# Pre-norm mean of squares at the junctions: where the two tile halves are added, and the matmuls and semaphore counts that follow

A Trainium2 kernel in raw Bass, reviewed for correctness before it was run.

## The reference

~~~python
import math
import jax, jax.numpy as jnp
from jax import lax
import numpy as np
D_MODEL = 1024
BATCH = 1
SEQ = 256
DEPTH = 2
CHUNK = 64
N_MIXERS = 4
Q_BLOCK = 128
EPS = 1e-6
GMLP_CHUNK = 128
GMLP_WIDTH = 1024
GMLP_GROUPS = 8
GMLP_GROUP_DIM = GMLP_WIDTH // GMLP_GROUPS
DIFF_HEADS = 8
DIFF_HEAD_DIM = 64
DIFF_V_DIM = 2 * DIFF_HEAD_DIM
FOX_HEADS = 16
FOX_HEAD_DIM = 64
RNN_WIDTH = 1280
RNN_BLOCKS = 16
RNN_BLOCK_DIM = RNN_WIDTH // RNN_BLOCKS
RNN_CONV = 4
RGLRU_C = 8.0
D_FF = 2816
FFN_CONV = 3
REL_BUCKETS = 32
REL_MAX_DIST = 128
N_A = (DEPTH - 0 + N_MIXERS - 1) // N_MIXERS
N_B = (DEPTH - 1 + N_MIXERS - 1) // N_MIXERS
N_C = (DEPTH - 2 + N_MIXERS - 1) // N_MIXERS
N_D = (DEPTH - 3 + N_MIXERS - 1) // N_MIXERS
def rmsnorm(x, g):
    xf = x.astype(jnp.float32)
    y = xf * lax.rsqrt(jnp.mean(xf * xf, axis=-1, keepdims=True) + EPS)
    return (y * g.astype(jnp.float32)).astype(x.dtype)
def layernorm(x, g, b):
    xf = x.astype(jnp.float32)
    mu = jnp.mean(xf, axis=-1, keepdims=True)
    var = jnp.mean(jnp.square(xf - mu), axis=-1, keepdims=True)
    y = (xf - mu) * lax.rsqrt(var + EPS)
    return (y * g.astype(jnp.float32) + b.astype(jnp.float32)).astype(x.dtype)
def causal_dwconv(x, w, b):
    K, C = w.shape
    y = lax.conv_general_dilated(x, w[:, None, :].astype(x.dtype), window_strides=(1,),
                                 padding=[(K - 1, 0)], dimension_numbers=('NWC', 'WIO', 'NWC'),
                                 feature_group_count=C)
    return y + b.astype(x.dtype)
def chunk_mask(qpos, kpos):
    return (kpos[None, :] // CHUNK) <= (qpos[:, None] // CHUNK)
def t5_bucket(rel):
    half = REL_BUCKETS // 2
    max_exact = half // 2
    n = jnp.abs(rel)
    ret = jnp.where(rel > 0, half, 0)
    nf = jnp.maximum(n, 1).astype(jnp.float32)
    large = max_exact + (jnp.log(nf / max_exact) / math.log(REL_MAX_DIST / max_exact)
                         * (half - max_exact)).astype(jnp.int32)
    large = jnp.minimum(large, half - 1)
    return ret + jnp.where(n < max_exact, n, large)
def gmlp_mixer(x, w_in, ln_g, ln_b, w_s, b_s, w_out):
    B, S, _ = x.shape
    z = jax.nn.gelu(x @ w_in)
    u, v = z[..., :GMLP_WIDTH], z[..., GMLP_WIDTH:]
    v = layernorm(v, ln_g, ln_b)
    v = v.reshape(B, S // GMLP_CHUNK, GMLP_CHUNK, GMLP_GROUPS, GMLP_GROUP_DIM)
    p = jnp.arange(GMLP_CHUNK)
    mask = (p[None, :] // CHUNK) <= (p[:, None] // CHUNK)
    ws = jnp.where(mask[None], w_s, jnp.zeros((), w_s.dtype))
    v = jnp.einsum('gpq,bnqgc->bnpgc', ws, v) + b_s.T[None, None, :, :, None]
    return (u * v.reshape(B, S, GMLP_WIDTH)) @ w_out
def diff_attention(x, w_in, lam, sub_g, w_out, rel_bias, lambda_init):
    B, S, _ = x.shape
    H, d = DIFF_HEADS, DIFF_HEAD_DIM
    hq = H * 2 * d
    qkv = x @ w_in
    q = qkv[..., :hq].reshape(B, S, H, 2, d).transpose(0, 2, 1, 3, 4)
    k = qkv[..., hq:2 * hq].reshape(B, S, H, 2, d).transpose(0, 2, 1, 3, 4)
    v = qkv[..., 2 * hq:].reshape(B, S, H, DIFF_V_DIM).transpose(0, 2, 1, 3)
    lamf = lam.astype(jnp.float32)
    lam_full = jnp.exp(jnp.sum(lamf[0] * lamf[1])) - jnp.exp(jnp.sum(lamf[2] * lamf[3])) + lambda_init
    scale = d ** -0.5
    outs = []
    for q0 in range(0, S, Q_BLOCK):
        end = q0 + Q_BLOCK
        qpos = q0 + jnp.arange(Q_BLOCK)
        kpos = jnp.arange(end)
        bias = rel_bias[t5_bucket(kpos[None, :] - qpos[:, None])].astype(jnp.float32).transpose(2, 0, 1)
        s = jnp.einsum('bhqid,bhkid->ibhqk', q[:, :, q0:end], k[:, :, :end]).astype(jnp.float32) * scale + bias
        s = jnp.where(chunk_mask(qpos, kpos), s, -jnp.inf)
        p = jax.nn.softmax(s, axis=-1)
        attn = (p[0] - lam_full * p[1]).astype(v.dtype)
        outs.append(jnp.einsum('bhqk,bhkd->bhqd', attn, v[:, :, :end]))
    o = jnp.concatenate(outs, axis=2)
    o = rmsnorm(o, sub_g) * (1.0 - lambda_init)
    return o.transpose(0, 2, 1, 3).reshape(B, S, H * DIFF_V_DIM) @ w_out
def forgetting_attention(x, w_in, b_f, w_out):
    B, S, _ = x.shape
    H, d = FOX_HEADS, FOX_HEAD_DIM
    hd = H * d
    proj = x @ w_in
    q = proj[..., :hd].reshape(B, S, H, d).transpose(0, 2, 1, 3)
    k = proj[..., hd:2 * hd].reshape(B, S, H, d).transpose(0, 2, 1, 3)
    v = proj[..., 2 * hd:3 * hd].reshape(B, S, H, d).transpose(0, 2, 1, 3)
    f_logit = proj[..., 3 * hd:].astype(jnp.float32) + b_f.astype(jnp.float32)
    cum = jnp.cumsum(jax.nn.log_sigmoid(f_logit), axis=1).transpose(0, 2, 1)
    scale = d ** -0.5
    outs = []
    for q0 in range(0, S, Q_BLOCK):
        end = q0 + Q_BLOCK
        qpos = q0 + jnp.arange(Q_BLOCK)
        kpos = jnp.arange(end)
        decay = cum[:, :, q0:end, None] - cum[:, :, None, :end]
        s = jnp.einsum('bhqd,bhkd->bhqk', q[:, :, q0:end], k[:, :, :end]).astype(jnp.float32) * scale + decay
        s = jnp.where(kpos[None, :] <= qpos[:, None], s, -jnp.inf)
        p = jax.nn.softmax(s, axis=-1).astype(v.dtype)
        outs.append(jnp.einsum('bhqk,bhkd->bhqd', p, v[:, :, :end]))
    o = jnp.concatenate(outs, axis=2)
    return o.transpose(0, 2, 1, 3).reshape(B, S, hd) @ w_out
def _linear_recurrence_combine(left, right):
    a1, b1 = left
    a2, b2 = right
    return (a1 * a2, a2 * b1 + b2)
def rglru_block(x, w_in, conv_w, conv_b, w_r, b_r, w_i, b_i, lam, w_out):
    B, S, _ = x.shape
    z = x @ w_in
    gate, xr = z[..., :RNN_WIDTH], z[..., RNN_WIDTH:]
    xr = causal_dwconv(xr, conv_w, conv_b).astype(jnp.float32)
    xb = xr.reshape(B, S, RNN_BLOCKS, RNN_BLOCK_DIM)
    r = jax.nn.sigmoid(jnp.einsum('bsnc,ncd->bsnd', xb, w_r.astype(jnp.float32)).reshape(B, S, RNN_WIDTH)
                       + b_r.astype(jnp.float32))
    i = jax.nn.sigmoid(jnp.einsum('bsnc,ncd->bsnd', xb, w_i.astype(jnp.float32)).reshape(B, S, RNN_WIDTH)
                       + b_i.astype(jnp.float32))
    log_a = -RGLRU_C * r * jax.nn.softplus(-lam.astype(jnp.float32))
    a = jnp.exp(log_a)
    u = jnp.sqrt(-jnp.expm1(2.0 * log_a)) * (i * xr)
    _, h = lax.associative_scan(_linear_recurrence_combine, (a, u), axis=1)
    y = h.astype(x.dtype) * jax.nn.gelu(gate)
    return y @ w_out
def conv_ffn(x, w_up, conv_w, conv_b, w_down):
    h = causal_dwconv(x @ w_up, conv_w, conv_b)
    g, u = h[..., :D_FF], h[..., D_FF:]
    return (jax.nn.gelu(g) * u) @ w_down
def first_inputs(seed: int = 0) -> dict:
    key = jax.random.key(seed)
    ks = jax.random.split(key, 32)
    f32 = jnp.float32
    def nrm(i, shape, scale):
        return scale * jax.random.normal(ks[i], shape, f32)
    D = D_MODEL
    a8 = jax.random.uniform(ks[28], (N_D, RNN_WIDTH), f32, 0.9, 0.999)
    a_base = a8 ** (1.0 / RGLRU_C)
    return {
        "x": nrm(0, (BATCH, SEQ, D), 1.0),
        "norm_g": 1.0 + nrm(1, (DEPTH, 4, D), 0.1),
        "ffn_w_up": nrm(2, (DEPTH, D, 2 * D_FF), D ** -0.5),
        "ffn_conv_w": nrm(3, (DEPTH, FFN_CONV, 2 * D_FF), FFN_CONV ** -0.5),
        "ffn_conv_b": nrm(4, (DEPTH, 2 * D_FF), 0.01),
        "ffn_w_down": nrm(5, (DEPTH, D_FF, D), D_FF ** -0.5),
        "rel_bias": nrm(6, (REL_BUCKETS, DIFF_HEADS), 0.5),
        "a_w_in": nrm(7, (N_A, D, 2 * GMLP_WIDTH), D ** -0.5),
        "a_ln_g": 1.0 + nrm(8, (N_A, GMLP_WIDTH), 0.1),
        "a_ln_b": nrm(9, (N_A, GMLP_WIDTH), 0.05),
        "a_w_s": nrm(10, (N_A, GMLP_GROUPS, GMLP_CHUNK, GMLP_CHUNK), GMLP_CHUNK ** -0.5),
        "a_b_s": 1.0 + nrm(11, (N_A, GMLP_GROUPS, GMLP_CHUNK), 0.1),
        "a_w_out": nrm(12, (N_A, GMLP_WIDTH, D), GMLP_WIDTH ** -0.5),
        "b_w_in": nrm(13, (N_B, D, 3 * DIFF_HEADS * DIFF_V_DIM), D ** -0.5),
        "b_lam": nrm(14, (N_B, 4, DIFF_HEAD_DIM), 0.1),
        "b_sub_g": 1.0 + nrm(15, (N_B, DIFF_V_DIM), 0.1),
        "b_w_out": nrm(16, (N_B, DIFF_HEADS * DIFF_V_DIM, D), (DIFF_HEADS * DIFF_V_DIM) ** -0.5),
        "c_w_in": nrm(17, (N_C, D, 3 * FOX_HEADS * FOX_HEAD_DIM + FOX_HEADS), D ** -0.5),
        "c_b_f": jax.random.uniform(ks[18], (N_C, FOX_HEADS), f32, 3.0, 6.0),
        "c_w_out": nrm(19, (N_C, FOX_HEADS * FOX_HEAD_DIM, D), (FOX_HEADS * FOX_HEAD_DIM) ** -0.5),
        "d_w_in": nrm(20, (N_D, D, 2 * RNN_WIDTH), D ** -0.5),
        "d_conv_w": nrm(21, (N_D, RNN_CONV, RNN_WIDTH), RNN_CONV ** -0.5),
        "d_conv_b": nrm(22, (N_D, RNN_WIDTH), 0.01),
        "d_w_r": nrm(23, (N_D, RNN_BLOCKS, RNN_BLOCK_DIM, RNN_BLOCK_DIM), RNN_BLOCK_DIM ** -0.5),
        "d_b_r": nrm(24, (N_D, RNN_WIDTH), 0.05),
        "d_w_i": nrm(25, (N_D, RNN_BLOCKS, RNN_BLOCK_DIM, RNN_BLOCK_DIM), RNN_BLOCK_DIM ** -0.5),
        "d_b_i": nrm(26, (N_D, RNN_WIDTH), 0.05),
        "d_lam": jnp.log(a_base) - jnp.log1p(-a_base),
        "d_w_out": nrm(27, (N_D, RNN_WIDTH, D), RNN_WIDTH ** -0.5),
    }
def first_block(x, norm_g, ffn_w_up, ffn_conv_w, ffn_conv_b, ffn_w_down, rel_bias,
              a_w_in, a_ln_g, a_ln_b, a_w_s, a_b_s, a_w_out,
              b_w_in, b_lam, b_sub_g, b_w_out,
              c_w_in, c_b_f, c_w_out,
              d_w_in, d_conv_w, d_conv_b, d_w_r, d_b_r, d_w_i, d_b_i, d_lam, d_w_out):
    h = x
    for layer in range(DEPTH):
        m = layer % N_MIXERS
        j = layer // N_MIXERS
        y = rmsnorm(h, norm_g[layer, 0])
        if m == 0:
            y = gmlp_mixer(y, a_w_in[j], a_ln_g[j], a_ln_b[j], a_w_s[j], a_b_s[j], a_w_out[j])
        elif m == 1:
            lambda_init = 0.8 - 0.6 * math.exp(-0.3 * layer)
            y = diff_attention(y, b_w_in[j], b_lam[j], b_sub_g[j], b_w_out[j], rel_bias, lambda_init)
        elif m == 2:
            y = forgetting_attention(y, c_w_in[j], c_b_f[j], c_w_out[j])
        else:
            y = rglru_block(y, d_w_in[j], d_conv_w[j], d_conv_b[j], d_w_r[j], d_b_r[j],
                            d_w_i[j], d_b_i[j], d_lam[j], d_w_out[j])
        h = h + rmsnorm(y, norm_g[layer, 1])
        y = rmsnorm(h, norm_g[layer, 2])
        y = conv_ffn(y, ffn_w_up[layer], ffn_conv_w[layer], ffn_conv_b[layer], ffn_w_down[layer])
        h = h + rmsnorm(y, norm_g[layer, 3])
    return h
N_A_2 = DEPTH // 2
N_B_2 = DEPTH - N_A_2
POOL_WINDOWS = (2, 4, 8, 16)
POOL_GROUPS = len(POOL_WINDOWS)
GC = D_MODEL // POOL_GROUPS
N_HEADS = 16
HEAD_DIM = D_MODEL // N_HEADS
D_FF_2 = 4 * D_MODEL
def rms_norm(x, g):
    xf = x.astype(jnp.float32)
    y = xf * lax.rsqrt(jnp.mean(xf * xf, axis=-1, keepdims=True) + EPS)
    return (y * g.astype(jnp.float32)).astype(x.dtype)
def pool_mixer(h, w_grp, scale):
    B, S, D = h.shape
    hf = h.astype(jnp.float32)
    cp = jnp.concatenate([jnp.zeros((B, 1, D), jnp.float32), lax.cumsum(hf, axis=1)], axis=1)
    pos = jnp.arange(S, dtype=jnp.int32)
    outs = []
    for g, w in enumerate(POOL_WINDOWS):
        sl = slice(g * GC, (g + 1) * GC)
        upper = cp[:, 1:, sl]
        lower = jnp.concatenate([jnp.zeros((B, w - 1, GC), jnp.float32), cp[:, :S + 1 - w, sl]], axis=1)
        count = jnp.minimum(pos + 1, w).astype(jnp.float32)[None, :, None]
        outs.append((upper - lower) / count - hf[:, :, sl])
    y = jnp.stack(outs, axis=2)
    y = jnp.einsum('bsgc,gcd->bsgd', y, w_grp.astype(jnp.float32)).reshape(B, S, D)
    return (y * scale.astype(jnp.float32)).astype(h.dtype)
def stick_breaking_attention(q, k, v):
    S = q.shape[2]
    inv_sqrt_d = 1.0 / float(np.sqrt(HEAD_DIM))
    outs = []
    for i in range(S // Q_BLOCK):
        kv_len = (i + 1) * Q_BLOCK
        q_blk = q[:, :, i * Q_BLOCK:kv_len]
        k_blk = k[:, :, :kv_len]
        v_blk = v[:, :, :kv_len]
        z = jnp.einsum('bhqd,bhkd->bhqk', q_blk, k_blk,
                       preferred_element_type=jnp.float32) * inv_sqrt_d
        t_idx = i * Q_BLOCK + jnp.arange(Q_BLOCK, dtype=jnp.int32)[:, None]
        s_idx = jnp.arange(kv_len, dtype=jnp.int32)[None, :]
        mask = s_idx < t_idx
        log1m = jnp.where(mask, -jax.nn.softplus(z), 0.0)
        excl = lax.cumsum(log1m, axis=3, reverse=True) - log1m
        a = jnp.where(mask, jnp.exp(jax.nn.log_sigmoid(z) + excl), 0.0)
        outs.append(jnp.einsum('bhqk,bhkd->bhqd', a, v_blk.astype(jnp.float32)))
    return jnp.concatenate(outs, axis=2).astype(q.dtype)
def sq_relu_mlp(h, w_up, w_down):
    u = jnp.matmul(h, w_up)
    return jnp.matmul(jnp.square(jax.nn.relu(u)), w_down)
def second_inputs(seed: int = 0) -> dict:
    key = jax.random.key(seed)
    ks = jax.random.split(key, 16)
    D, HD = D_MODEL, N_HEADS * HEAD_DIM
    nrm = lambda k, shape, fan_in: jax.random.normal(k, shape, jnp.float32) * (fan_in ** -0.5)
    gain = lambda k, shape: 1.0 + 0.05 * jax.random.normal(k, shape, jnp.float32)
    return {
        "x": jax.random.normal(ks[0], (BATCH, SEQ, D), jnp.float32),
        "pool_w": nrm(ks[1], (N_A_2, POOL_GROUPS, GC, GC), GC),
        "pool_scale": 0.5 + jax.random.uniform(ks[2], (N_A_2, D), jnp.float32),
        "w_q": nrm(ks[3], (N_B_2, D, HD), D),
        "w_kv": nrm(ks[4], (D, 2 * HD), D),
        "kv_norm_g": gain(ks[5], (D,)),
        "w_o": nrm(ks[6], (N_B_2, HD, D), HD),
        "w_up": nrm(ks[7], (DEPTH, D, D_FF_2), D),
        "w_down": nrm(ks[8], (DEPTH, D_FF_2, D), D_FF_2),
        "mix_pre_g": gain(ks[9], (DEPTH, D)),
        "mix_post_g": gain(ks[10], (DEPTH, D)),
        "mlp_pre_g": gain(ks[11], (DEPTH, D)),
        "mlp_post_g": gain(ks[12], (DEPTH, D)),
    }
def second_block(x, pool_w, pool_scale, w_q, w_kv, kv_norm_g, w_o, w_up, w_down,
              mix_pre_g, mix_post_g, mlp_pre_g, mlp_post_g):
    B, S, D = x.shape
    HD = N_HEADS * HEAD_DIM
    k = v = None
    for layer in range(DEPTH):
        h = rms_norm(x, mix_pre_g[layer])
        if layer < N_A_2:
            m = pool_mixer(h, pool_w[layer], pool_scale[layer])
        else:
            j = layer - N_A_2
            q = jnp.matmul(h, w_q[j]).reshape(B, S, N_HEADS, HEAD_DIM).transpose(0, 2, 1, 3)
            o = stick_breaking_attention(q, k, v)
            m = jnp.matmul(o.transpose(0, 2, 1, 3).reshape(B, S, HD), w_o[j])
        x = x + rms_norm(m, mix_post_g[layer])
        h = rms_norm(x, mlp_pre_g[layer])
        x = x + rms_norm(sq_relu_mlp(h, w_up[layer], w_down[layer]), mlp_post_g[layer])
        if layer == N_A_2 - 1:
            kv = jnp.matmul(rms_norm(x, kv_norm_g), w_kv).reshape(B, S, 2, N_HEADS, HEAD_DIM)
            k = kv[:, :, 0].transpose(0, 2, 1, 3)
            v = kv[:, :, 1].transpose(0, 2, 1, 3)
    return x
def setup_inputs(seed=0):
    out = dict(first_inputs(seed))
    for name, value in second_inputs(seed + 1).items():
        if name != "x":
            out[name + "_2"] = value
    return out
def reference(
    x, norm_g, ffn_w_up, ffn_conv_w, ffn_conv_b, ffn_w_down, rel_bias, a_w_in, a_ln_g, a_ln_b,
    a_w_s, a_b_s, a_w_out, b_w_in, b_lam, b_sub_g, b_w_out, c_w_in, c_b_f, c_w_out, d_w_in,
    d_conv_w, d_conv_b, d_w_r, d_b_r, d_w_i, d_b_i, d_lam, d_w_out, pool_w_2, pool_scale_2,
    w_q_2, w_kv_2, kv_norm_g_2, w_o_2, w_up_2, w_down_2, mix_pre_g_2, mix_post_g_2, mlp_pre_g_2,
    mlp_post_g_2,
):
    x = first_block(
        x, norm_g, ffn_w_up, ffn_conv_w, ffn_conv_b, ffn_w_down, rel_bias, a_w_in, a_ln_g,
        a_ln_b, a_w_s, a_b_s, a_w_out, b_w_in, b_lam, b_sub_g, b_w_out, c_w_in, c_b_f, c_w_out,
        d_w_in, d_conv_w, d_conv_b, d_w_r, d_b_r, d_w_i, d_b_i, d_lam, d_w_out,
    )
    return second_block(
        x, pool_w_2, pool_scale_2, w_q_2, w_kv_2, kv_norm_g_2, w_o_2, w_up_2, w_down_2,
        mix_pre_g_2, mix_post_g_2, mlp_pre_g_2, mlp_post_g_2,
    )
_drawn_inputs = setup_inputs
def setup_inputs(seed=0):
    import zlib
    import numpy as np
    out = dict(_drawn_inputs(seed))
    spreads = {}
    factors = {'ffn_conv_b': 4.173, 'kv_norm_g_2': 2.983}
    for name, (base, spread) in spreads.items():
        noise = np.random.default_rng([zlib.crc32(name.encode()), seed]).standard_normal(out[name].shape)
        drawn = base * np.exp(spread * noise) if base else spread * noise
        out[name] = __import__('jax').numpy.asarray(drawn.astype(out[name].dtype))
    for name, factor in factors.items():
        out[name] = (out[name] * factor).astype(out[name].dtype)
    return out
~~~

## The kernel before

This version passed the check below.

Parts that the change does not touch are left out, as marked.

~~~python
import math
from contextlib import ExitStack
import numpy as np
import concourse.bass as bass
from concourse import mybir
F32 = mybir.dt.float32
F32R = mybir.dt.float32r
ALU = mybir.AluOpType
ACT = mybir.ActivationFunctionType
AX = mybir.AxisListType
P = 128
T = 256
D = 1024
DT = D // P
NB = 4
EPS = 1e-6
FF = 2816
FT = FF // P
FI = FT // 2
F2 = 4096
MI = F2 // P // 2
UNIT = 16 * P
RAW = 3
CUT = 3
WARM = 36
LAG = 2
TURN = 6
HD = 64
QK_SCALE = HD ** -0.5
LAMBDA_INIT = 0.8 - 0.6 * math.exp(-0.3)
WINDOWS = (2, 4, 8, 16)
PAD = 16
NEG = -1e30
BUCKETS = 32
REL = 384
KEYS = 3 * P
U_GMLP = 0
U_FFN0 = U_GMLP + 12
U_DIFF = U_FFN0 + 3 * FI
U_FFN1 = U_DIFF + 16
U_POOL = U_FFN1 + 3 * FI
U_MLP0 = U_POOL + 1
U_STICK = U_MLP0 + 2 * MI
U_MLP1 = U_STICK + 16
UNITS = U_MLP1 + 2 * MI
PIECES = 4
PIECED = 2
PIECE = UNIT // PIECES
J_START, J_GMLP, J_FFN0, J_DIFF, J_FFN1, J_POOL, J_MLP0, J_STICK, J_MLP1 = range(-1, 8)
COLS = {}
# ... lines 51 to 56 left out
NCOL = _at
STICK_AT = {2: 0, 4: 1, 5: 2, 6: 3, 8: 4, 9: 5, 10: 6, 11: 7}
LN_DONE = 11
ROW_LN_G, ROW_LN_B, ROW_BS, ROW_LAM = 0, D, 2 * D, 3 * D
NROW = 3 * D + 4 * HD
def norm_col(layer, n):
    return COLS["norm_g"] + (4 * layer + n) * DT
def build(nc, xT, cols, rows, ws, wsT, rel_bias, onehot, line_dram, lines_dram, out):
    ctx = ExitStack()
    with ctx:
        def sb(name, shape, dt=F32):
            return ctx.enter_context(nc.sbuf_tensor(name, shape, dt))
        def sem(name):
            return ctx.enter_context(nc.semaphore(name))
# ... lines 71 to 142 left out
        HW = T + 2
# ... lines 144 to 152 left out
        acc = ctx.enter_context(nc.psum_tensor("acc", [P, NB, 2 * T], F32))
        wk = ctx.enter_context(nc.psum_tensor("wk", [P, NB, 2 * T], F32))
# ... lines 155 to 171 left out
        bhi_ready, blo_ready = sem("bhi_ready"), sem("blo_ready")
        x_squared, x_partial, x_summed = sem("x_squared"), sem("x_partial"), sem("x_summed")
        mean2_done, sd2_ready, rs2_ready = sem("mean2_done"), sem("sd2_ready"), sem("rs2_ready")
        out_stored = sem("out_stored")
# ... lines 176 to 249 left out
        GAINS = {
# ... lines 251 to 253 left out
            J_DIFF: (norm_col(1, 1), [norm_col(1, 2)]),
            J_FFN1: (norm_col(1, 3), [COLS["mix_pre"]]),
            J_POOL: (None, [COLS["mlp_pre"]]),
            J_MLP0: (COLS["mlp_post"], [COLS["mix_pre"] + DT, COLS["kv_norm"]]),
# ... lines 258 to 260 left out
        LAST = {J_START: -1, J_GMLP: U_FFN0 - 1, J_FFN0: U_DIFF - 1, J_DIFF: U_FFN1 - 1, J_FFN1: U_POOL - 1,
# ... lines 262 to 265 left out
        LATE = (J_FFN0, J_FFN1)
# ... lines 267 to 269 left out
        acc_t = acc[:, :, :].rearrange("p b (e t) -> p (b e) t", e=2)
        sq_t = sq[:, :, :].rearrange("p b (e t) -> p (b e) t", e=2)
        x_b = x[:, :, :].rearrange("p (b e) t -> p b (e t)", e=2)
        rs2_two = rs2[:, 0:T].unsqueeze(1).broadcast_to([P, 2, T])
        def per_token(n):
            return n in (J_START, J_FFN0, J_FFN1, J_MLP0)
        def tiles_first(n):
            return 4 if n == J_MLP1 else 2
# ... lines 278 to 290 left out
        def result(n):
            return wk if n in (J_GMLP, J_DIFF, J_STICK) else acc
        def stick_out(t):
            return wk[:, 3, 0:T] if t < DT - 2 else acc[:, t - (DT - 2), 0:T]
        def two(ap):
            return ap.rearrange("p (e t) -> p e t", e=2)
# ... lines 297 to 333 left out
        def _(pool):
            pool.memset(mean1[:, :], 1.0 / D).then_inc(consts_set, 1)
            pool.memset(ones[:, :], 1.0).then_inc(consts_set, 1)
            pool.memset(warm[:, :], 0.0).then_inc(consts_set, 1)
# ... lines 338 to 361 left out
            def junction(n):
                for j in range(tiles_first(n), DT):
                    pool.wait_ge(term_ready, DT * n + term_order(n).index(j) + 1)
                    pool.tensor_tensor(x[:, j, :], x[:, j, :], sq_t[:, j, :], ALU.add).then_inc(x_rest, 1)
            def ffn_step(l, i, it=None):
                gate_up(pool, l, i, it)
# ... lines 368 to 378 left out
            for j in range(4):
# ... lines 380 to 386 left out
                pool.wait_ge(o_mean, 4 * j + 2)
                pool.tensor_scalar(o_ms[:, c], o_ms[:, c], 1.0 / P, EPS, ALU.mult, ALU.add).then_inc(o_mean, 1)
                pool.wait_ge(o_mean, 4 * j + 3)
                pool.tensor_tensor(o_rs[:, c], o_ms[:, c], minus_half[:, :], ALU.pow).then_inc(o_mean, 1)
# ... lines 391 to 421 left out
            ffn_phase(1)
            for n in (J_FFN1, J_POOL, J_MLP0, J_STICK, J_MLP1):
                junction(n)
        @block.tensor
        def _(pe):
            def three(o, w, wl, h, l, first, last):
                pe.matmul(o, w, h, start=first, stop=False, skip_group_check=True)
                pe.matmul(o, w, l, start=False, stop=False, skip_group_check=True)
                return pe.matmul(o, wl, h, start=False, stop=last, skip_group_check=True)
            def unit_feat(u, bank, hi=a_hi, lo=a_lo, it=None, x_at=None, x_sem=alo_ready):
                pe.wait_ge(lo_ready, plus(u + 1, TURN, it))
                wh = w_hi[:, u % CUT, :].rearrange("p (k m) -> p k m", k=DT)
                wl = w_lo[:, u % CUT, :].rearrange("p (k m) -> p k m", k=DT)
                for k in range(DT):
                    if x_at is not None:
                        pe.wait_ge(x_sem, x_at + k + 1)
                    for m in range(2):
                        c = slice(m * P, (m + 1) * P)
                        mm = three(wk[:, bank, m * T:(m + 1) * T], wh[:, k, c], wl[:, k, c],
                                   hi[:, k, :], lo[:, k, :], k == 0 and m == 0, k == DT - 1)
                mm.then_inc(unit_done, 1)
            def unit_token(u, bank, x_at=None, hi=a_hi, lo=a_lo, res=wk):
                if u >= PIECED:
                    pe.wait_ge(lo_ready, u + 1)
                wh = w_hi[:, u % CUT, :].rearrange("p (k m) -> p k m", k=DT)
                wl = w_lo[:, u % CUT, :].rearrange("p (k m) -> p k m", k=DT)
                for k in range(DT):
                    if u < PIECED and k % 2 == 0:
                        if k < DT - 2:
                            pe.wait_ge(piece_lo, (PIECES - 1) * u + k // 2 + 1)
# ... lines 452 to 455 left out
                    for n in range(2):
                        c = slice(n * P, (n + 1) * P)
                        mm = three(res[:, bank, n * T:(n + 1) * T], hi[:, k, c], lo[:, k, c],
                                   wh[:, k, :], wl[:, k, :], k == 0 and n == 0, k == DT - 1)
                mm.then_inc(unit_done, 1)
            def unit_down(u, k_hi, k_lo, first, it=None, res=acc, last_bank=None):
                pe.wait_ge(lo_ready, plus(u + 1, TURN, it))
                wh = w_hi[:, u % CUT, :].rearrange("p (k m) -> p k m", k=2)
                wl = w_lo[:, u % CUT, :].rearrange("p (k m) -> p k m", k=2)
                for m in range(DT):
                    if last_bank is not None and m == DT - 2:
                        pe.wait_ge(*last_bank)
                    for kk in range(2):
                        c = slice(m * P, (m + 1) * P)
                        mm = three(res[:, m // 2, (m % 2) * T:(m % 2 + 1) * T], wh[:, kk, c], wl[:, kk, c],
                                   k_hi(kk), k_lo(kk), first and kk == 0 and m % 2 == 0, False)
                mm.then_inc(unit_done, 1)
            def square_mean(n, mean):
                for b in (0, NB - 1):
                    if b == 0:
                        pe.wait_ge(acc_added, 2 * (n + 1))
                    else:
                        pe.wait_ge(acc_squared, NB * (n + 1))
                    for e in range(2):
                        mm = pe.matmul(mean, mean1[:, :], sq[:, b, e * T:(e + 1) * T],
                                       start=b == 0 and e == 0, stop=b > 0 and e == 1, skip_group_check=True)
                mm.then_inc(mean_done, 1)
                if n != J_MLP1:
                    keep_warm((acc if result(n) is wk else wk)[:, 1, 0:T], WARM)
            def last_down(n, u, k_hi, k_lo, res=acc, mean=wk[:, 3, 0:T]):
                pe.wait_ge(lo_ready, u + 1)
                wh = w_hi[:, u % CUT, :].rearrange("p (k m) -> p k m", k=2)
                wl = w_lo[:, u % CUT, :].rearrange("p (k m) -> p k m", k=2)
                for b in range(NB):
                    for m in (2 * b, 2 * b + 1):
                        c = slice(m * P, (m + 1) * P)
                        for kk in range(2):
                            mm = three(res[:, b, (m % 2) * T:(m % 2 + 1) * T], wh[:, kk, c], wl[:, kk, c],
                                       k_hi(kk), k_lo(kk), False, kk == 1)
                    mm.then_inc(unit_done if b == NB - 1 else bank_done, 1)
                square_mean(n, mean)
            def keep_warm(bank, count):
                for _ in range(count):
                    pe.matmul(bank, warm[:, 0:P], warm[:, :], start=True, stop=True,
                              skip_group_check=True)
            def x_mean(n):
                pe.wait_ge(x_summed, n + 2)
                for e in range(2 if n != J_FFN1 else 0):
                    mm = pe.matmul(wk[:, 3, 0:T], mean1[:, :], sq[:, 0, e * T:(e + 1) * T],
                              start=e == 0, stop=e == 1, skip_group_check=True)
                for tt in range(2 if per_token(n) else 0):
                    for e in range(2):
                        mm = pe.matmul(wk[:, 3, T + tt:T + tt + 1], sq[:, 0, e * T + tt * P:e * T + (tt + 1) * P],
                                       mean1[:, 0:1], start=n == J_FFN1 and tt == 0 and e == 0, stop=e == 1,
                                       skip_group_check=True)
                mm.then_inc(mean2_done, 1)
            pe.wait_ge(consts_set, 10)
            def line_by_position():
                pe.wait_ge(rel_landed, 32)
                pe.matmul(wk[0:8, 2, 0:REL], relb[:, :], hot[:, :], start=True, stop=True).then_inc(line_made, 1)
            def spatial():
                pe.wait_ge(ln_step, LN_DONE)
                pe.wait_ge(wst_masked, 1)
                for g in range(8):
                    for n in range(2):
                        c = (g % 2) * T + n * P
                        mm = pe.matmul(acc[:, g // 2, c:c + P], gv[:, n, g * P:(g + 1) * P], wst[:, g, :],
                                       start=True, stop=True, skip_group_check=True)
                    if g % 2:
                        mm.then_inc(spatial_done, 1)
            for q in range(4):
                unit_token(U_GMLP + q, q, x_at=0 if q == 0 else None, res=acc)
                if q == 1:
                    line_by_position()
                    x_mean(J_START)
            for q in range(4):
                if q == 2:
                    pe.wait_ge(line_copied, 1)
                if q == 3:
                    pe.wait_ge(sd2_ready, 1)
                    spatial()
                unit_feat(U_GMLP + 4 + q, q)
            def b_pair(q):
                return lambda kk: b_hi[:, 2 * q + kk, :], lambda kk: b_lo[:, 2 * q + kk, :]
            for q in range(3):
                pe.wait_ge(gate_lo, q + 1)
                unit_down(U_GMLP + 8 + q, *b_pair(q), q == 0, res=wk, last_bank=(u_scaled, 4) if q == 0 else None)
            pe.wait_ge(gate_lo, 4)
            last_down(J_GMLP, U_GMLP + 11, *b_pair(3), res=wk, mean=acc[:, 0, 0:T])
            def ffn_up(l, base, i, it=None, x_at=None, mean_of=None):
                s = ffn[l]
                ua, ub, _ = ffn_units(base, i)
                if i >= 2:
                    pe.wait_ge(s["padded"], plus(2 * (i - 2) + 2, 4, it))
                unit_feat(ua, 2 * (i % 2), it=it, x_at=x_at)
                if mean_of is not None:
                    pe.wait_ge(sd2_ready, mean_of + 2)
                unit_feat(ub, 2 * (i % 2) + 1, it=it)
            def ffn_down(l, base, i, it=None):
                s = ffn[l]
# ... lines 556 to 571 left out
            def diff_scores(h):
# ... lines 573 to 575 left out
                for m in range(2):
                    r = slice(HD * m, HD * m + HD)
                    pe.matmul(acc[:, 2 * e + m, 0:2 * P], qT[r, h, P:2 * P], kT[r, h, 0:2 * P],
                              start=True, stop=True, skip_group_check=True)
                    mm = pe.matmul(acc[:, 2 * e + m, 2 * P:3 * P], qT[r, h, 0:P], kT[r, h, 0:P],
                                   start=True, stop=True, skip_group_check=True)
                mm.then_inc(scores_done, 1)
            def diff_turn(h):
# ... lines 584 to 588 left out
            def diff_av(h):
# ... lines 590 to 592 left out
                pe.matmul(acc[:, 2 * e + 1, 0:P], prT[:, e, 0:P], av[:, 0, v],
                          start=True, stop=True, skip_group_check=True)
                pe.matmul(acc[:, 2 * e + 1, P:T], prT[:, e, P:2 * P], av[:, 0, v],
                          start=True, stop=False, skip_group_check=True)
                pe.matmul(acc[:, 2 * e + 1, P:T], prT[:, e, 2 * P:3 * P], av[:, 1, v],
                          start=False, stop=True, skip_group_check=True).then_inc(av_done, 1)
            def diff_back(j):
                for h in (2 * j, 2 * j + 1):
# ... lines 601 to 638 left out
            pe.wait_ge(dv_ready, 8)
            unit_down(U_DIFF + 12, *b_pair(0), True, res=wk)
            outputs_pair(3)
            unit_down(U_DIFF + 13, *b_pair(1), False, res=wk)
            diff_back(3)
            unit_down(U_DIFF + 14, *b_pair(2), False, res=wk)
            pe.wait_ge(o_lo, 8)
            last_down(J_DIFF, U_DIFF + 15, *b_pair(3), res=wk, mean=acc[:, 0, 0:T])
            ffn_phase(1, U_FFN1, J_DIFF)
            pe.wait_ge(lo_ready, U_POOL + 1)
            wh = w_hi[:, U_POOL % CUT, :].rearrange("p (g k m) -> p g k m", g=4, k=2)
            wl = w_lo[:, U_POOL % CUT, :].rearrange("p (g k m) -> p g k m", g=4, k=2)
            for g in range(4):
                for kk in range(2):
                    pe.wait_ge(alo_ready, ahi_before[J_FFN1] + 2 * g + kk + 1)
                    for n in range(2):
                        c = slice(n * P, (n + 1) * P)
                        mm = three(acc[:, g, n * T:(n + 1) * T], a_hi[:, 2 * g + kk, c], a_lo[:, 2 * g + kk, c],
                                   wh[:, g, kk, :], wl[:, g, kk, :], kk == 0 and n == 0, kk == 1)
                mm.then_inc(unit_done if g == NB - 1 else pool_mapped, 1)
            x_mean(J_FFN1)
            pe.wait_ge(band_ready, 2 * len(WINDOWS))
            for g in range(4):
                pe.wait_ge((pz_even, pz_odd)[g % 2], 2 * (g // 2 + 1))
                for m in range(2):
                    f = slice((2 * g + m) * P, (2 * g + m + 1) * P)
                    pe.matmul(acc[:, g, m * T:(m + 1) * T], pz[:, 0, f], band[:, g, 0:T],
                              start=True, stop=False, skip_group_check=True)
                    mm = pe.matmul(acc[:, g, m * T + P:(m + 1) * T], pz[:, 1, f], band[:, g, T:T + P],
                                   start=False, stop=True, skip_group_check=True)
                mm.then_inc(pool_done if g == NB - 1 else bank_done, 1)
            square_mean(J_POOL, wk[:, 3, 0:T])
            def mlp_up(l, base, i, it=None, x_at=None):
                s = mlp[l]
# ... lines 673 to 694 left out
            def stick_z(t):
                if t:
                    pe.wait_ge(z_masked, t)
                for e in range(2):
                    r = slice(HD * e, HD * e + HD)
                    pe.matmul(acc[:, e, 0:2 * P], kT[r, t, 0:P], qT[r, t, 0:2 * P],
                              start=True, stop=True, skip_group_check=True)
                    mm = pe.matmul(acc[:, e, 2 * P:3 * P], kT[r, t, P:2 * P], qT[r, t, P:2 * P],
                                   start=True, stop=True, skip_group_check=True)
                mm.then_inc(z_done, 1)
            def stick_cum(t):
# ... lines 706 to 708 left out
                for e in range(2):
                    pe.matmul(acc[:, 2 + e, 0:2 * P], tri[:, :], sp[:, t % 2, e, 0:2 * P],
                              start=True, stop=False, skip_group_check=True)
                    pe.matmul(acc[:, 2 + e, P:2 * P], ones[:, :], sp[:, t % 2, e, 2 * P:3 * P],
                              start=False, stop=True, skip_group_check=True)
                    mm = pe.matmul(acc[:, 2 + e, 2 * P:3 * P], tri[:, :], sp[:, t % 2, e, 2 * P:3 * P],
                                   start=False, stop=True, skip_group_check=True)
                mm.then_inc(cum_done, 1)
            def stick_av(t):
# ... lines 718 to 720 left out
                for e in range(2):
                    h = 2 * t + e
                    o = stick_out(t)[HD * e:HD * e + HD, :]
                    pe.matmul(o[:, 0:T], av[:, 0, h * HD:(h + 1) * HD], ab[:, e, 0:2 * P],
                              start=True, stop=False, skip_group_check=True)
                    mm = pe.matmul(o[:, P:T], av[:, 1, h * HD:(h + 1) * HD], ab[:, e, 2 * P:3 * P],
                                   start=False, stop=True, skip_group_check=True)
                mm.then_inc(so_done, 1)
            def stick_step(t):
# ... lines 730 to 736 left out
            for c in range(12):
# ... lines 738 to 740 left out
                if t is not None:
                    if t % 2 == 0 and t < DT:
                        pe.wait_ge(sq_ready, t // 2 + 1)
                        pe.wait_ge(sk_ready, t // 2 + 1)
# ... lines 745 to 750 left out
            pe.wait_ge(so_lo, 2)
            unit_down(U_STICK + 12, *o_pair(0), True, res=wk, last_bank=(so_lo, 6))
            stick_step(8)
            unit_down(U_STICK + 13, *o_pair(1), False, res=wk)
            stick_step(9)
            unit_down(U_STICK + 14, *o_pair(2), False, res=wk)
            pe.wait_ge(so_lo, 8)
            last_down(J_STICK, U_STICK + 15, *o_pair(3), res=wk, mean=acc[:, 2, 0:T])
            mlp_phase(1, U_MLP1, J_STICK)
        @block.scalar
        def _(act):
# ... lines 762 to 765 left out
            def junction(n):
# ... lines 767 to 769 left out
                else:
                    if n not in LATE and n != J_POOL:
                        split_hi(act, last - 1 + CUT)
                    for b in range(NB):
                        if b == NB - 1 and n == J_POOL:
                            act.wait_ge(pool_done, 1)
                        elif b == NB - 1:
# ... lines 777 to 783 left out
                        else:
                            sqi = act.activation(sq[:, b, :], result(n)[:, b, :], ACT.Square)
                        sqi.then_inc(acc_squared, 1)
                        if b == 0 and n in LATE:
                            split_hi(act, last - 1 + CUT)
                    act.wait_ge(mean_done, n + 1)
                    mean = {J_GMLP: acc[:, 0, 0:T], J_DIFF: acc[:, 0, 0:T], J_STICK: acc[:, 2, 0:T]}.get(n, wk[:, 3, 0:T])
                    act.activation(sd1[:, :], mean, ACT.Sqrt, bias=eps[:, 0:1]).then_inc(sd1_ready, 1)
                if n == J_MLP1:
                    return
                for g, dst, done in zip(GAINS[n][1], (a_hi, b_hi), (ahi_ready, bhi_ready)):
                    for j in range(DT):
# ... lines 796 to 799 left out
                        hi_of(dst[:, j, :], x[:, j, :], done, scale=prm[:, g + j:g + j + 1])
                        if n == J_START and j % 2:
                            piece_hi_of(act, 0, j // 2)
                        if dst is a_hi and j % 2:
                            act.activation(sq[:, j // 2, :], x_b[:, j // 2, :], ACT.Square).then_inc(x_squared, 1)
                for c in range(PIECES if n == J_START else 0):
                    piece_hi_of(act, 1, c)
                for u in early_splits(n):
                    split_hi(act, u)
                act.wait_ge(mean2_done, n + 2)
                c = slice(T if n == J_FFN1 else 0, T + 2 if per_token(n) else T)
                act.activation(sd2[:, c], wk[:, 3, c], ACT.Sqrt, bias=eps[:, 0:1]).then_inc(sd2_ready, 1)
                if n in (J_START, J_GMLP, J_DIFF):
                    act.activation(table[:, :], eps[:, :], ACT.Gelu_apprx_tanh)
            def token_copy(u, q, bank, dst, func, done, src=wk):
                act.wait_ge(unit_done, u + 1)
                for n in range(2):
# ... lines 817 to 834 left out
            def gate_high(b):
                act.wait_ge(gate_step, 2 * b + 2)
                hi_of(b_hi[:, 2 * b:2 * b + 2, :], two(sq[:, b, :]), gate_hi)
            for q in range(3):
                split_hi(act, U_GMLP + 4 + q + CUT)
# ... lines 840 to 939 left out
            ffn_phase(1, U_FFN1)
            junction(J_FFN1)
            act.wait_ge(rs2_ready, J_FFN1 + 2)
            for g in (0, 2):
                group_mapped(act, g)
# ... lines 945 to 1008 left out
        def _(dve):
            def junction(n):
# ... lines 1011 to 1013 left out
                def term(j):
                    dve.scalar_tensor_tensor(out=sq_t[:, j, :], in0=two(result(n)[:, j // 2, :])[:, j % 2, :],
                                             scalar=post_gain(n, j), in1=rs1[:, :], op0=ALU.mult, op1=ALU.mult)\
                       .then_inc(term_ready, 1)
                def add(j):
                    dve.wait_ge(term_ready, DT * n + term_order(n).index(j) + 1)
                    dve.tensor_tensor(x[:, j, :], x[:, j, :], sq_t[:, j, :], ALU.add).then_inc(x_first, 1)
                def low(k, j):
                    hi, lo, got, done = ((a_hi, a_lo, ahi_ready, alo_ready), (b_hi, b_lo, bhi_ready, blo_ready))[k]
                    dve.wait_ge(got, (ahi_before[n] if k == 0 else 0) + j + 1)
                    dve.scalar_tensor_tensor(out=lo[:, j, :], in0=x[:, j, :], scalar=prm[:, pre[k] + j:pre[k] + j + 1],
                                             in1=hi[:, j, :].bitcast(F32), op0=ALU.mult, op1=ALU.subtract)\
                       .then_inc(done, 1)
                if posts:
                    if n not in LATE and n != J_POOL:
                        split_lo(dve, last - 1 + CUT)
                    for b in (1, 2):
                        dve.wait_ge(acc_squared, NB * n + b + 1)
                        if b == 2:
                            dve.wait_ge(acc_added, 2 * n + 1)
                        dve.tensor_tensor(sq[:, 0, :], sq[:, 0, :], sq[:, b, :], ALU.add).then_inc(acc_added, 1)
                    if n in LATE:
                        split_lo(dve, last - 1 + CUT)
                    dve.wait_ge(sd1_ready, n + 1)
                    dve.reciprocal(rs1[:, :], sd1[:, :]).then_inc(rs1_ready, 1)
                    dve.wait_ge(rs1_ready, n + 1)
                    for j in term_order(n):
                        term(j)
                        if j < tiles_first(n):
                            add(j)
                        elif pre:
                            low(0, j - 2)
                    if pre:
                        low(0, DT - 2)
                        low(0, DT - 1)
                else:
                    dve.wait_ge(prm_landed, 16)
                    for j in range(DT):
                        dve.wait_ge(x_landed[j // 2], 16)
                        low(0, j)
                        if j % 2:
                            piece_lo_of(dve, 0, j // 2)
                if n == J_MLP1:
                    return
                if n == J_START:
                    for c in range(PIECES):
                        piece_lo_of(dve, 1, c)
                if len(pre) == 2:
                    for j in range(DT):
                        low(1, j)
                dve.wait_ge(x_squared, NB * (n + 1) + NB)
                dve.tensor_tensor(sq[:, 0, :], sq[:, 0, :], sq[:, 1, :], ALU.add).then_inc(x_partial, 1)
                dve.tensor_tensor(sq[:, 2, :], sq[:, 2, :], sq[:, 3, :], ALU.add).then_inc(x_partial, 1)
                dve.wait_ge(x_partial, 2 * (n + 1) + 2)
                dve.tensor_tensor(sq[:, 0, :], sq[:, 0, :], sq[:, 2, :], ALU.add).then_inc(x_summed, 1)
                for u in early_splits(n) if n != J_FFN1 else ():
                    split_lo(dve, u)
                    if u == 2:
                        dve.wait_ge(line_made, 1)
                        dve.tensor_copy(line[:, :], wk[0:8, 2, 0:REL]).then_inc(line_copied, 1)
                dve.wait_ge(sd2_ready, n + 2)
                c = slice(T if n == J_FFN1 else 0, T + 2 if per_token(n) else T)
                dve.reciprocal(rs2[:, c], sd2[:, c]).then_inc(rs2_ready, 1)
                dve.wait_ge(rs2_ready, n + 2)
            def feat_copy(u, bank, dst, done):
                dve.wait_ge(unit_done, u + 1)
                dve.tensor_tensor(dst, two(wk[:, bank, :]), rs2_two, ALU.mult).then_inc(done, 1)
            dve.memset(eps[:, :], EPS).then_inc(eps_set, 1)
            junction(J_START)
            dve.wait_ge(rest_landed, 16)
            cs, cp = COLS["pool_scale"], COLS["mix_post"]
            dve.tensor_tensor(pool_g[:, :], prm[:, cs:cs + DT], prm[:, cp:cp + DT], ALU.mult).then_inc(pg_ready, 1)
            dve.tensor_scalar(sub_gain[:, :], prm[:, COLS["sub_g"]:COLS["sub_g"] + 1], 1.0 - LAMBDA_INIT, None,
                              ALU.mult).then_inc(sub_ready, 1)
            for half in range(2):
                if half == 0:
                    split_lo(dve, U_GMLP + 1 + CUT)
                else:
                    split_lo(dve, U_GMLP + 2 + CUT)
                dve.wait_ge(v_gelu, 4 * half + 4)
                for n in range(2):
                    dve.bn_stats(stats[:, 2 * n + half, :], gv[:, n, half * 512:(half + 1) * 512]).then_inc(ln_step, 1)
            dve.wait_ge(ln_step, 4)
            for n in range(2):
                dve.bn_aggr(mv[:, n, :], stats[:, 2 * n:2 * n + 2, :]).then_inc(ln_step, 1)
            def norm_v():
                dve.wait_ge(ln_sd_ready, 1)
                dve.reciprocal(ln_rs, ln_sd).then_inc(ln_step, 1)
                dve.wait_ge(ln_step, 7)
                for n in range(2):
                    dve.tensor_scalar(gv[:, n, :], gv[:, n, :], mv[:, n, 0:1], ln_rs[:, n:n + 1],
                                      ALU.subtract, ALU.mult).then_inc(ln_step, 1)
                split_lo(dve, U_GMLP + 3 + CUT)
                dve.wait_ge(row_landed, 32)
                dve.memset(wst[HD:P, :, 0:HD], 0.0).then_inc(wst_masked, 1)
                lam_row = row[:, ROW_LAM:ROW_LAM + 4 * HD].rearrange("p (a b d) -> p a b d", a=2, b=2)
                dve.tensor_tensor(lam_t[:, :, :], lam_row[:, :, 0, :], lam_row[:, :, 1, :], ALU.mult).then_inc(lam_step, 1)
                dve.wait_ge(lam_step, 1)
                dve.tensor_reduce(lam_s[:, :], lam_t[:, :, :], AX.X, ALU.add).then_inc(lam_step, 1)
                for at, op, k in ((ROW_LN_G, ALU.mult, 9), (ROW_LN_B, ALU.add, 10)):
                    r = row[:, at:at + D].unsqueeze(1).broadcast_to([P, 2, D])
                    dve.wait_ge(ln_step, k)
# ... lines 1116 to 1118 left out
            def gate(b):
                dve.wait_ge(spatial_done, b + 1)
                bs = row[:, ROW_BS + 2 * b * P:ROW_BS + (2 * b + 2) * P].rearrange("p (g t) -> p g t", g=2)
                bs = bs.unsqueeze(2).broadcast_to([P, 2, 2, P])
                dve.tensor_tensor(sq[:, b, :].rearrange("p (g n t) -> p g n t", g=2, n=2),
                                  acc[:, b, :].rearrange("p (g n t) -> p g n t", g=2, n=2), bs, ALU.add)\
                   .then_inc(gate_step, 1)
                dve.wait_ge(gate_step, 2 * b + 1)
                dve.wait_ge(u_gelu, b + 1)
                dve.tensor_tensor(two(sq[:, b, :]), two(sq[:, b, :]), uT[:, 2 * b:2 * b + 2, :], ALU.mult)\
                   .then_inc(gate_step, 1)
            def gate_low(b):
                dve.wait_ge(gate_hi, b + 1)
                dve.tensor_tensor(b_lo[:, 2 * b:2 * b + 2, :], two(sq[:, b, :]), b_hi[:, 2 * b:2 * b + 2, :].bitcast(F32),
                                  ALU.subtract).then_inc(gate_lo, 1)
            norm_v()
# ... lines 1135 to 1152 left out
            def ffn_step(l, base, i, it=None):
# ... lines 1154 to 1156 left out
                for a, u in ((0, ua), (1, ub)):
                    dve.wait_ge(unit_done, plus(u + 1, TURN, it))
                    dve.tensor_tensor(hb[:, p + a, :, 2:HW], two(wk[:, p + a, :]), rs2_two, ALU.mult)\
                       .then_inc(s["padded"], 1)
                    if i > LAG or a:
                        split_lo(dve, u + CUT, it)
                    dve.wait_ge(s["tap2"], plus(4 * i + 2 * a + 2, 8, it))
                    for tap in (1, 0):
                        if tap == 0:
                            dve.wait_ge(s["taps"], plus(8 * i + 4 * a + 2, 16, it))
                        for q in range(2):
                            col = COLS["conv_w"] + (3 * l + tap) * 2 * FT + q * FT + 2 * i + a
                            dve.scalar_tensor_tensor(out=cv[:, p + a, q, :], in0=hb[:, p + a, q, tap:tap + T],
                                                     scalar=prm[:, bass.ds(plus(col, 4, it), 1)],
                                                     in1=cv[:, p + a, q, :], op0=ALU.mult, op1=ALU.add)\
                               .then_inc(s["taps"], 1)
                if i < LAG:
# ... lines 1174 to 1190 left out
            def diff_bias(h):
                e = h % 2
                dve.wait_ge(scores_done, h + 1)
                dve.scalar_tensor_tensor(out=sc_m[:, e, :, :], in0=acc[:, 2 * e:2 * e + 2, 0:KEYS], scalar=QK_SCALE,
                                         in1=bias[:, h, :].unsqueeze(1).broadcast_to([P, 2, KEYS]),
                                         op0=ALU.mult, op1=ALU.add).then_inc(scores_biased, 1)
                dve.wait_ge(scores_biased, h + 1)
                dve.tensor_reduce(mx[:, e, 2:4], sc_m[:, e, :, 0:2 * P], AX.X, ALU.max).then_inc(max_ready, 1)
# ... lines 1199 to 1201 left out
            def diff_combine(h):
# ... lines 1203 to 1211 left out
                for n, c in ((1, slice(0, 2 * P)), (0, slice(2 * P, 3 * P))):
                    dve.scalar_tensor_tensor(out=pr[:, e, c], in0=sc_m[:, e, 1, c], scalar=second[:, e, n:n + 1],
                                             in1=sc_m[:, e, 0, c], op0=ALU.mult, op1=ALU.add).then_inc(attn_ready, 1)
            def diff_norm(j):
                dve.wait_ge(o_rms, j + 1)
# ... lines 1217 to 1229 left out
            dve.wait_ge(lam_step, 3)
            dve.tensor_scalar(lam[:, 3:4], lam[:, 2:3], -LAMBDA_INIT, None, ALU.add).then_inc(lam_step, 1)
            dve.wait_ge(sub_ready, 1)
            dve.wait_ge(bias_masked, 2)
# ... lines 1234 to 1254 left out
            ffn_phase(1, U_FFN1)
            junction(J_FFN1)
            for g in (1, 3):
                group_mapped(dve, g)
# ... lines 1259 to 1264 left out
            def mlp_step(l, base, i, it=None):
# ... lines 1266 to 1268 left out
                dve.wait_ge(unit_done, plus(u + 1, TURN, it))
                dve.scalar_tensor_tensor(out=two(rl[:, p, :]), in0=two(wk[:, p, :]), scalar=0.0, in1=rs2_two,
                                         op0=ALU.max, op1=ALU.mult).then_inc(s["relu"], 1)
                if i:
# ... lines 1273 to 1290 left out
            def stick_step(t, split=None):
                if t < DT:
# ... lines 1293 to 1295 left out
                    dve.scalar_tensor_tensor(out=zs[:, t % 2, :, :], in0=acc[:, 0:2, 0:KEYS], scalar=QK_SCALE,
                                             in1=tmask[:, :].unsqueeze(1).broadcast_to([P, 2, KEYS]),
                                             op0=ALU.mult, op1=ALU.add).then_inc(z_masked, 1)
                if 1 <= t <= DT:
                    dve.wait_ge(cum_done, t)
                    dve.wait_ge(z_masked, t)
                    z = zs[:, (t - 1) % 2, :, :]
                    dve.tensor_tensor(z, z, acc[:, 2:4, 0:KEYS], ALU.subtract).then_inc(logw_ready, 1)
                if split is not None and t < DT - 1:
                    split_lo(dve, split)
                if t >= 2:
                    dve.wait_ge(so_hi, t - 1)
                    dve.tensor_tensor(o_lo_t[:, t - 2, :], stick_out(t - 2), o_hi_t[:, t - 2, :].bitcast(F32),
                                      ALU.subtract).then_inc(so_lo, 1)
                if split is not None and t == DT - 1:
                    split_lo(dve, split)
                if t < DT:
                    dve.wait_ge(z_log, t + 1)
                    dve.wait_ge(z_masked, t + 1)
                    dve.scalar_tensor_tensor(out=sp[:, t % 2, :, :], in0=zs[:, t % 2, :, :], scalar=0.0, in1=eb,
                                             op0=ALU.max, op1=ALU.add).then_inc(sp_ready, 1)
            for c in range(12):
                j, kind = divmod(c, 3)
# ... lines 1319 to 1321 left out
                if (j, kind) == (0, 0):
                    feat_copy(u + 1, 1, kT[:, 0:2, :], sk_ready)
                elif kind == 1 and j:
                    feat_copy(u, 1, kT[:, 2 * j:2 * j + 2, :], sk_ready)
                if c in STICK_AT:
# ... lines 1327 to 1358 left out
def kernel(**inputs):
# ... lines 1360 to 1398 left out
    args = {k: nc.dram_tensor(k, v.shape, F32, kind="ExternalInput").ap() for k, v in arrays.items()}
    line_dram = nc.dram_tensor("line_dram", (8, REL), F32, kind="Internal").ap()
    lines_dram = nc.dram_tensor("lines_dram", (P, 8 * REL), F32, kind="Internal").ap()
    out = nc.dram_tensor("out", (P, DT, T), F32, kind="ExternalOutput").ap()
# ... lines 1403 to 1407 left out
~~~

## The change

At each junction the residual `x` is squared into `sq`, and its mean over 1024 channels feeds the next norm. The Vector engine used to fold the four banks into `sq[:, 0, :]` and leave the two 256-token halves for TensorE to add in PSUM. Now one more Vector add folds the halves into `sq[:, 0, 0:T]`. `x_mean` therefore needs one matmul for the broadcast mean and one per token tile, which halves its fp32 matmuls.

~~~diff
--- before.py
+++ after.py
@@ -499,16 +499,14 @@
                     pe.matmul(bank, warm[:, 0:P], warm[:, :], start=True, stop=True,
                               skip_group_check=True)
             def x_mean(n):
                 pe.wait_ge(x_summed, n + 2)
-                for e in range(2 if n != J_FFN1 else 0):
-                    mm = pe.matmul(wk[:, 3, 0:T], mean1[:, :], sq[:, 0, e * T:(e + 1) * T],
-                              start=e == 0, stop=e == 1, skip_group_check=True)
+                if n != J_FFN1:
+                    mm = pe.matmul(wk[:, 3, 0:T], mean1[:, :], sq[:, 0, 0:T], start=True, stop=True,
+                                   skip_group_check=True)
                 for tt in range(2 if per_token(n) else 0):
-                    for e in range(2):
-                        mm = pe.matmul(wk[:, 3, T + tt:T + tt + 1], sq[:, 0, e * T + tt * P:e * T + (tt + 1) * P],
-                                       mean1[:, 0:1], start=n == J_FFN1 and tt == 0 and e == 0, stop=e == 1,
-                                       skip_group_check=True)
+                    mm = pe.matmul(wk[:, 3, T + tt:T + tt + 1], sq[:, 0, tt * P:(tt + 1) * P], mean1[:, 0:1],
+                                   start=True, stop=True, skip_group_check=True)
                 mm.then_inc(mean2_done, 1)
             pe.wait_ge(consts_set, 10)
             def line_by_position():
                 pe.wait_ge(rel_landed, 32)
@@ -1063,10 +1061,12 @@
                         low(1, j)
                 dve.wait_ge(x_squared, NB * (n + 1) + NB)
                 dve.tensor_tensor(sq[:, 0, :], sq[:, 0, :], sq[:, 1, :], ALU.add).then_inc(x_partial, 1)
                 dve.tensor_tensor(sq[:, 2, :], sq[:, 2, :], sq[:, 3, :], ALU.add).then_inc(x_partial, 1)
-                dve.wait_ge(x_partial, 2 * (n + 1) + 2)
-                dve.tensor_tensor(sq[:, 0, :], sq[:, 0, :], sq[:, 2, :], ALU.add).then_inc(x_summed, 1)
+                dve.wait_ge(x_partial, 3 * (n + 1) + 2)
+                dve.tensor_tensor(sq[:, 0, :], sq[:, 0, :], sq[:, 2, :], ALU.add).then_inc(x_partial, 1)
+                dve.wait_ge(x_partial, 3 * (n + 1) + 3)
+                dve.tensor_tensor(sq[:, 0, 0:T], sq[:, 0, 0:T], sq[:, 0, T:2 * T], ALU.add).then_inc(x_summed, 1)
                 for u in early_splits(n) if n != J_FFN1 else ():
                     split_lo(dve, u)
                     if u == 2:
                         dve.wait_ge(line_made, 1)
~~~

## The check

The check is the build for the chip, then a run in the instruction-level simulator with its race detector on. The run must end, and the outputs must be finite and agree with the reference within bounds. The ways it can end:

A. it passes
B. a data race: two accesses to the same memory (SBUF, PSUM or DRAM) that nothing orders, a PSUM bank conflict among them
C. a semaphore race: a wait that different increments can meet, or an increment or clear that is not ordered with a wait and can change what the wait sees
D. deadlock or hang: instructions wait on each other for ever, whether the build finds the cycle, the simulator stops, or the run times out
E. NaN or inf turns up in an output or on the way
F. wrong values: finite, but they differ from the reference by more than the check allows
G. a read of memory that was never written or still holds another tile's data, or an access out of bounds
H. the build refuses the kernel: no space, an operand or instruction that the hardware rules do not allow, or a check of the builder such as low-precision accumulation
I. the chip stops the program with an error

## The review, before the run

**Semaphore `x_partial`.** It was raised twice per junction and is now raised three times. Junctions run in order from `J_START` (-1) to `J_STICK` (6); `J_MLP1` returns before this code.
- At n = -1 the two bank adds bring it to 2 and the wait is 3·0+2 = 2. The third add brings it to 3 and the wait is 3·0+3 = 3.
- At n = 0 the counts are 5 and 6, and the waits are 5 and 6. At n = 6 they are 23 and 24.
- Every increment and every shown wait is on the Vector queue, so no other engine's increment can satisfy a wait early and no cycle can form.
- A wait on `x_partial` in the omitted lines would now be off. None is shown, and the fence to other engines is `x_summed`.

**Semaphore `x_summed`.** It is still raised once per junction, now by the last add. `pe.wait_ge(x_summed, n + 2)` sees 1 at n = -1 and 8 at n = 6, as before.

**`sq` read-after-write.** The new add reads `sq[:, 0, 0:T]` and `sq[:, 0, T:2 * T]`, both written by the preceding Vector add. The skill's VectorE page says program order alone does not make this safe. Here `dve.wait_ge(x_partial, 3 * (n + 1) + 3)` orders it. Output and first input coincide exactly, and both inputs start at partition 0.

**`sq` reuse.** TensorE now reads only `0:T`, after `x_summed`. The upper half is last read by the add that raises `x_summed`. The chain `x_summed`, `mean2_done`, `sd2_ready`, `rs2_ready` still closes before the Vector engine leaves the junction. Later writers such as `gate` or the next `ACT.Square` follow it.

**Arithmetic.** After the bank folds, `sq[:, 0, e*T + t]` holds four channel tiles for half e. Adding the halves gives all eight, and contracting 128 partitions with `1.0 / D` gives the mean over 1024. The token form uses `sq[:, 0, tt * P:(tt + 1) * P]`, the old slice without `e * T`. Only the fp32 order of addition changes.

**PSUM bank `wk[:, 3]`.** This place deserves the least trust. Each matmul now has `start=True`, where formerly only the first in the bank did.
- By the skill's PSUM page, a start clears the written bits of the whole bank in the quadrants touched, but not the data.
- Column `T` clears the bits for `0:T`, and column `T + 1` clears them again, yet every output is finished by a single matmul and nothing later accumulates onto it.
- The earlier kernel relies on the same thing. `diff_scores` and `stick_z` write `0:2 * P` and `2 * P:3 * P` of one bank with two starts and then read both; `spatial` puts four starts in one bank.
- The first x-mean matmul already carried a start in each junction, `J_FFN1` included, so no accumulation group that was safe before can be newly damaged.

**Which matmul signals.** `mm` is always defined. For `J_GMLP`, `J_DIFF`, `J_POOL` and `J_STICK` it is the single mean; for `J_START`, `J_FFN0` and `J_MLP0` it is token column 1. For `J_FFN1` the first branch is skipped, but `per_token` is true. Matmuls complete in order, so `mean2_done` covers all the outputs. ACT reads `wk[:, 3, c]` only after it, so there is no bank conflict.

**Uninitialised reads.** `J_FFN1` reads only `T:T+2`, and both columns are written. Where `per_token` is false, only `0:T` is read.

**Shapes and dtypes.** The mean output is [128, 256] within one bank. The token matmul keeps its 128-column stationary operand and one-column moving operand. No dtype changes.

Chances: A 95%, B 1%, C 1%, D 0.5%, E 0.3%, F 1.2%, G 0.3%, H 0.5%, I 0.2%.

Forecast: A.

## The result

The version passed the check.

## Which parts matter

Each of these was run through the same check:

- the change without its part at lines 503 to 510 (from `for e in range(2 if n != J_FFN1 else 0):`) of the kernel before: gave wrong values ("output 0 (1, 256, 1024): relative error 1.696e-01 (under 2e-2 is asked for); farthest at (0, 170, 84): -0.6171225309371948 for -3.219034433364868")
- the change without its part at lines 1067 to 1068 (from `dve.wait_ge(x_partial, 2 * (n + 1) + 2)`) of the kernel before: gave wrong values ("output 0 (1, 256, 1024): relative error 3.368e-01 (under 2e-2 is asked for); farthest at (0, 195, 995): -0.8562522530555725 for -6.034854888916016")

## Why

The change moves one addition. After the bank folds, `sq[:, 0, e * T + t]` holds the squares of four channel tiles for half `e`. Before, TensorE summed the halves by accumulating two matmuls. Now the Vector engine sums them into `sq[:, 0, 0:T]`, and each output takes one matmul.

The two parts must go together, and both left-out runs show it.

- **Old `x_mean`, new Vector add.** `sq[:, 0, 0:T]` already holds all eight tiles and `T:2 * T` still holds four, so the old two-step matmul counts those four twice. The mean is too large. The run gave wrong values, relative error 1.696e-01.
- **New `x_mean`, old Vector fold.** The matmul reads only `0:T`, which holds four of the eight tiles, and still divides by 1024. The mean is too small. The run gave wrong values, relative error 3.368e-01.

Both runs failed on values alone. The old counts are consistent on the Vector side, and `x_summed` rises once per junction either way.

**Order of the Vector adds.** `x_partial` now rises three times per junction, so the waits became `3 * (n + 1) + 2` and `3 * (n + 1) + 3`. At n = -1 they are 2 and 3, at n = 0 they are 5 and 6, at n = 6 they are 23 and 24. Each is the exact count after the adds it must follow.

A likely slip is to keep the stride of 2 in the old wait. At n = 0 the count starts at 3, and `2 * (n + 1) + 2` is 4, which the first bank add alone meets. The add that reads `sq[:, 2, :]` would then not be ordered after the add that writes it. At n = 1 the wait of 6 would be met before either add. Not run.

Dropping the second wait would leave the read of `sq[:, 0, T:2 * T]` unordered after its write. Not run.

**Order towards TensorE.** `x_summed` moved from the bank fold to the last add. `pe.wait_ge(x_summed, n + 2)` therefore still means that the operand is complete. Left on the third add, it could release TensorE while `sq[:, 0, 0:T]` was still being rewritten. Not run.

**The bank `wk[:, 3]`.** Every matmul in `x_mean` now has `start=True`. A later start clears the written bits of the bank, not its data. Each output, `0:T`, column `T` and column `T + 1`, is complete after its one matmul, so no lost bit matters. The old first matmul in each junction carried a start too, so the bank was already required to hold no open group there.

Had the two-step accumulation of a token column been kept with a start on both steps, the second would have replaced the first. Not run.

**The signal.** `mm` is bound in every junction: by the single mean where `per_token(n)` is false, by token column 1 where it is true. `J_FFN1` skips the mean but is in the `per_token` list.

The evidence does not settle whether the change saves time. By count, the matmuls in `x_mean` fall from 30 to 15 over the eight junctions, but a Vector add and a wait join the chain in each. No run isolates the new waits or the start flags.

## On a chip

The simulator pass with its race detector leaves open the timing, and nothing shown says whether the extra Vector add costs more than the saved matmuls. The repeated starts in `wk[:, 3]` rest on the Trainium skill's page "PSUM — Partial Sum Buffer", which reports from trn2 silicon that a start clears bits and not data. That the last two Vector adds do not depend on program order rests on the two `x_partial` waits in the code.

## The review in hindsight

The forecast was right. The deciding step was the arithmetic: "Adding the halves gives all eight, and contracting 128 partitions with `1.0 / D` gives the mean over 1024." Both left-out runs break exactly that balance and gave wrong values.

The semaphore count was also worked with real numbers at the first, second and last junction, which closed the slip a change of stride invites. It was rightly careful to say that a wait on `x_partial` outside the shown lines would be off; the pass gives no sign of one.

The review named the start flags in `wk[:, 3]` as the place of least trust and closed it by noting that "every output is finished by a single matmul". The runs do not test that place separately. They do show the weight of the pairing between the two parts: the review checked the new sum and the new operand together, but did not say what either part alone would give.

## What to carry to other kernels

When a partial sum moves from one engine to another, write down what each half of the buffer holds at the handover and check that the consumer counts each term exactly once; here each part alone gave wrong values. When a semaphore gains an increment per trip, recompute every wait's stride and offset at the first, second and last trip. When matmuls in one PSUM bank all carry a start, check that each output is complete after its own matmul, since a start clears the bank's written bits in the quadrants it writes but leaves the data outside its own output; check too that no other accumulation is open there.
